# A change to a kernel

A Trainium2 kernel in raw Bass. Each change is traced through the code before it is run; then its result is given, and at the end why.

## The inputs

From the reference program:

~~~python
D_MODEL = 1024
BATCH = 1
SEQ = 256
DEPTH = 2
N_MIXERS = 2
N_MLSTM = (DEPTH + 1) // 2
N_HGRN = DEPTH // 2
CHUNK = 64
M_HEADS = 8
M_DV = D_MODEL // M_HEADS
M_DQK = M_DV // 2
M_QK = M_HEADS * M_DQK
M_V = M_HEADS * M_DV
M_PROJ = 2 * M_QK + 2 * M_V + 2 * M_HEADS
CONV_K = 4
IGATE_CAP = 15.0
HG_EXPAND = 128
HG_HEADS = D_MODEL // HG_EXPAND
HG_DK = HG_EXPAND
HG_DV = D_MODEL // HG_HEADS
HG_PROJ = 2 * HG_HEADS * HG_DK + 2 * D_MODEL
D_FF = 2816
N_EXPERTS = 8
TOP_K = 2
D_FF_EXPERT = D_FF // 2
EPS = 1e-6
NEG = -1e30
F_FLOOR = 1e-30
DEPTH_2 = 1
MEM_LEN = 256
MOBA_HEADS = 8
MOBA_HEAD_DIM = 64
MOBA_BLOCK = 256
MOBA_TOPK = 3
FOX_HEADS = 8
FOX_HEAD_DIM = 64
MEM_HEADS = 4
MEM_HEAD_DIM = 128
Q_BLOCK = 128
ROPE_THETA = 500000.0
ROPE_FRACTION_DIV = 4
N_BRANCHES = 3
D_FF_2 = ((-((-8 * D_MODEL) // 3)) + 255) // 256 * 256
NORM_EPS = 1e-6
MOBA_WIDTH = MOBA_HEADS * MOBA_HEAD_DIM
FOX_WIDTH = FOX_HEADS * FOX_HEAD_DIM
MEM_WIDTH = MEM_HEADS * MEM_HEAD_DIM
def setup_inputs(seed=0):
    out = dict(first_inputs(seed))
    for name, value in second_inputs(seed + 1).items():
        if name != "x":
            out[name + "_2"] = value
    return out
def setup_inputs(seed=0):
    import zlib
    import numpy as np
    out = dict(_drawn_inputs(seed))
    spreads = {}
    factors = {'norm1_w': 3.685,
     'norm2_w': 2.859,
     'm_i_bias': 8.0,
     'm_conv_b': 8.0,
     'm_norm_w': 6.537,
     'h_norm_w': 4.588,
     'g_q_moba_2': 4.199,
     'g_k_moba_2': 5.651,
     'g_q_fox_2': 4.697,
     'g_k_fox_2': 4.615,
     'g_q_mem_2': 8.0,
     'g_k_mem_2': 8.0,
     'g_mem_2': 5.847,
     'b_forget_2': 32.272}
    for name, (base, spread) in spreads.items():
        noise = np.random.default_rng([zlib.crc32(name.encode()), seed]).standard_normal(out[name].shape)
        drawn = base * np.exp(spread * noise) if base else spread * noise
        out[name] = jnp.asarray(drawn.astype(out[name].dtype))
    for name, factor in factors.items():
        out[name] = (out[name] * factor).astype(out[name].dtype)
    return out
~~~

## The kernel

This version passes the check below. Parts that the changes do not touch are left out, as marked.

~~~python
from contextlib import ExitStack
import numpy as np
import concourse.bass as bass
from concourse import mybir
SEQ, D = 256, 1024
KT = D // 128
TT = SEQ // 128
M_HEADS, M_DQK, M_DV = 8, 64, 128
M_QK, M_V = M_HEADS * M_DQK, M_HEADS * M_DV
H_HEADS, H_D = 8, 128
D_FF, N_EXPERTS = 2816, 8
D_GROUP = D_FF // 2
# ... lines 13 to 24 left out
C_ID, C_CAUSAL, C_CAUSALT, C_COS, C_SIN, C_FOX, C_RANK, C_LEVEL = 0, 128, 256, 384, 400, 416, 434, 448
# ... lines 26 to 67 left out
M_BEFORE = "wwaawwwwwwawawaa"
# ... lines 69 to 121 left out
def build(nc, t, out):
# ... lines 123 to 125 left out
    with ctx:
        ctx.enter_context(nc.allow_non_contiguous_dma(reason="small parameters"))
        def sb(name, shape, dt=fp):
            return ctx.enter_context(nc.sbuf_tensor(name, shape, dt))
        def sem(name):
            return ctx.enter_context(nc.semaphore(name))
# ... lines 132 to 134 left out
        X = sb("X", [128, TT, D])
        AH = sb("AH", [128, KT, SEQ], fr)
        AL = sb("AL", [128, KT, SEQ], fr)
# ... lines 138 to 147 left out
        mod = sb("mod", [128, 4, KT])
# ... lines 149 to 153 left out
        with ExitStack() as plain:
            AF = plain.enter_context(nc.sbuf_tensor("AF", [128, KT, SEQ], fp))
            TS = plain.enter_context(nc.sbuf_tensor("TS", [128, TT, D], fp))
# ... lines 157 to 163 left out
        ss, rs = col[:, 0:16], col[:, 16:32]
# ... lines 165 to 176 left out
        scl = col[:, 224:232]
# ... lines 178 to 186 left out
        ada_used = sem("ada_used")
        ada_sum, gate_in, late_gate = sem("ada_sum"), sem("gate_in"), sem("late_gate")
        ps_free = sem("ps_free")
# ... lines 190 to 194 left out
        cleared, ones_set, consts_set = sem("cleared"), sem("ones_set"), sem("consts_set")
        rows_t, vec_set, cond_set = sem("rows_t"), sem("vec_set"), sem("cond_set")
        x_ready, x_part, tile_used, f_high = sem("x_ready"), sem("x_part"), sem("tile_used"), sem("f_high")
        sq_done = sem("sq_done")
        ts_ready, tp_done, a_ready = sem("ts_ready"), sem("tp_done"), sem("a_ready")
# ... lines 200 to 215 left out
        e_gather, e_high, e_in = sem("e_gather"), sem("e_high"), sem("e_in")
# ... lines 217 to 219 left out
        fcum_set, qk_ready, qk_set = sem("fcum_set"), sem("qk_ready"), sem("qk_set")
        fox_set = sem("fox_set")
# ... lines 222 to 227 stand in the diff
            return ap.rearrange("p (i n) -> p i n", i=TT)
        qk = Z[:, 0:2048].rearrange("p (k t) -> p k t", k=KT)
# ... lines 230 to 239 left out
        flatT = TS[:, :, :].rearrange("p i n -> p (i n)")
# ... lines 241 to 320 left out
        def _(sp):
# ... lines 322 to 333 left out
            def m_unit(w, wm, k0, nk, c0, n=512):
                slot = load(w, wm[:, k0:k0 + nk, c0:c0 + n], nk * n, lambda r: r.rearrange("p (k n) -> p k n", k=nk))
                u, _ = w.next_unit()
                w.free_at[slot] = (w_lo, u + 1)
# ... lines 338 to 346 left out
            def m_matrix(w, wm, c0, chunks, kts=KT):
                for c in range(chunks):
                    for k0 in range(0, kts, 4):
                        m_unit(w, wm, k0, 4, c0 + 512 * c)
# ... lines 351 to 428 left out
            sp.dma_start(out_rows[:, :, 0:512], X[:, :, 0:512]).then_inc(out_done, 16)
            for i in range(TT):
                sp.wait_ge(out_ready, i + 2)
                sp.dma_start(out_rows[:, i, 512:D], X[:, i, 512:D]).then_inc(out_done, 16)
            sp.wait_ge(out_done, 48)
        @block.gpsimd
        def _(pool):
            pool.memset(ones[:, :], 1.0).then_inc(ones_set, 1)
# ... lines 437 to 441 left out
        def _(act):
# ... lines 443 to 450 left out
            act.dma_start(X[:, :, :], t["x"][0].rearrange("(i p) n -> p i n", p=128)).then_inc(x_in, 16)
# ... lines 452 to 475 left out
            def root(n, c0=0):
                roots[0] += 1
                act.wait_ge(root_in, roots[0])
                act.activation(rs[:, c0:c0 + n], rs[:, c0:c0 + n], ACT.Sqrt).then_inc(root_out, 1)
            halves_set = [0]
            def second_half(scale, shift=None, split=True):
# ... lines 482 to 485 left out
                for k in range(4):
# ... lines 487 to 489 left out
                    else:
                        ins = act.activation(AF[:, 4 + k, :], src, ACT.Identity, bias=shift[:, 4 + k:5 + k],
                                             scale=scale[:, 4 + k:5 + k])
# ... lines 493 to 496 left out
            def features_high(scale, qs=(0, 1)):
                n = halves_set[0]
                halves_set[0] += qs[-1]
                for q in qs:
                    act.wait_ge(tp_done, FEATURE_TPS[n] - 1 + q)
                    bank = 2 * ((FEATURE_PAIRS[n] - 1 + q) % 4)
                    for k in range(4):
                        kk = 4 * q + k
                        act.activation(AH[:, kk, :], ps[:, bank + k // 2, SEQ * (k % 2):SEQ * (k % 2) + SEQ], ACT.Identity,
                                       scale=scale if isinstance(scale, float) else scale[:, kk:kk + 1]).then_inc(f_high, 1)
# ... lines 507 to 535 left out
            def memory_load():
                act.dma_start(TS[:, :, :], t["mem_2"][0].rearrange("(i p) n -> p i n", p=128)).then_inc(mem_in, 16)
# ... lines 538 to 544 left out
            def memory_high(bank, q):
                for k in range(4):
                    kk = 4 * q + k
                    ins = act.activation(AH[:, kk, :], ps[:, bank + k // 2, SEQ * (k % 2):SEQ * (k % 2) + SEQ], ACT.Identity,
                                         scale=vec[:, V_GMEM + kk:V_GMEM + kk + 1])
# ... lines 550 to 559 left out
            def expert(v, e, tiles, last=False):
# ... lines 561 to 567 left out
                def output(c):
                    act.wait_ge(w_used, first + 12 + 3 * (c + 1))
                    bank = banks[12 + 2 * c]
                    act.activation(e_out_h[:, 0:tiles, 512 * c:512 * c + 512], ps[:, bank:bank + tiles, :],
                                   ACT.Copy).then_inc(e_set, 1)
# ... lines 573 to 579 left out
                for j in range(LEAD, 18 + LEAD):
# ... lines 581 to 597 left out
                    if j == 17:
                        output(0)
                    if j == 18:
                        output(1)
            def two_experts(v, e, last=False):
# ... lines 603 to 608 left out
                def output(x, c):
                    act.wait_ge(w_used, first + 18 * x + 12 + 3 * (c + 1))
                    act.activation(e_out_h[:, x, 512 * c:512 * c + 512], ps[:, banks[E_DOWN[x][c]], :], ACT.Copy)\
                       .then_inc(e_set, 1)
# ... lines 613 to 622 left out
                    act.activation(AH[:, 4 * q:4 * q + 4, :], features_of(banks[E_GATHER[q]], 4, TT), ACT.Copy)\
                       .then_inc(e_high, 1)
                if last:
# ... lines 626 to 631 stand in the diff
                        if j == 3 and x == 0:
                            act.wait_ge(place_tp, e + 1)
                            act.activation(place[:, :, :].rearrange("p j t -> p (j t)"), ps[:, banks[0], :], ACT.Copy)\
# ... lines 635 to 643 left out
                                next_input(0)
                            hidden_high(x, 2)
                        if j == 17:
# ... lines 647 to 653 stand in the diff
            w = Walk()
            act.wait_ge(x_in, 16)
            act.wait_ge(cleared, 2)
            for i in range(TT):
                act.activation(AF[:, 4 * i:4 * i + 4, :].rearrange("p k t -> p (k t)"), X[:, i, :], ACT.Square,
                               accum_out=ss[:, i:i + 1]).then_inc(sq_done, 1)
            act.dma_start(bias8[0:8, 0:1], t["m_i_bias"].rearrange("o h -> h o")).then_inc(small_in, 16)
            act.dma_start(bias8[32:40, 1:2], t["m_f_bias"].rearrange("o h -> h o")).then_inc(small_in, 16)
# ... lines 662 to 667 stand in the diff
                    if kind == "a":
                        skip_raw(w, 1)
                    else:
                        hi(w)
            take(M_BEFORE[0:1])
            act.dma_start(cst[:, C_ID + 128:], t["shape_consts"][:, C_ID + 128:]).then_inc(cst_in, 16)
            act.wait_ge(mod_set, 1)
            second_half(scl, mod[:, 0, :])
# ... lines 676 to 678 left out
            take(M_BEFORE[1:5])
            act.wait_ge(g_vec, 1)
            act.activation(rows[:, 0, :], rows[:, 0, :], ACT.Tanh, bias=bias8[0:8, 2:3], scale=1.0 / 15.0)
            link(act.activation(rows[:, 3, :], rows[:, 2, :], ACT.Exp, scale=-1.0))
            act.activation(rows[:, 3, :], rows[:, 3, :], ACT.Ln, bias=1.0).then_inc(g_act, 1)
            take(M_BEFORE[5:7])
            act.wait_ge(g_vec, 2)
            act.activation(rows[:, 7, :], rows[:, 7, :], ACT.Exp, scale=-1.0).then_inc(g_act, 1)
            take(M_BEFORE[7:9])
            for q in range(2):
                act.wait_ge(conv_done, q + 1)
                act.activation(qk[:, 4 * q:4 * q + 4, :], qk[:, 4 * q:4 * q + 4, :], ACT.Silu).then_inc(qk_silu, 1)
                take(M_BEFORE[9 + 2 * q:11 + 2 * q])
            def values_out(c):
# ... lines 693 to 699 left out
                act.sem_inc(ps_free, 1)
# ... lines 701 to 703 left out
            def output_gate(c):
                act.wait_ge(w_used, 10 + 2 * c)
                act.activation(og[:, :, 512 * c:512 * c + 512], ps[:, 6:8, :], ACT.Tanh, scale=0.5).then_inc(ogs_set, 1)
                act.wait_ge(ogs_set, c + 1)
                act.sem_inc(ps_free, 1)
# ... lines 709 to 718 left out
            for slot in range(M_HEADS + 1):
                if slot in (3, 7):
                    output_gate(slot // 4)
                if slot < M_HEADS:
# ... lines 723 to 727 left out
                    act.activation(em[:, h % 2, 256:384], ps[:, bank, 256:384], ACT.Exp, bias=gcol[:, 1, h:h + 1],
                                   scale=-1.0).then_inc(m_exp, 1)
# ... lines 730 to 791 left out
            def forget_out(c):
# ... lines 793 to 797 left out
                act.activation(hk[:, cut].rearrange("p (b n) -> p b n", b=2), src, ACT.Sigmoid, scale=-1.0).then_inc(u_free, 1)
                act.wait_ge(u_free, 2 * c + 1)
                act.wait_ge(h_vec, 2)
                for k in range(4 * c, 4 * c + 4):
                    one = slice(SEQ * k, SEQ * k + SEQ)
                    ins = act.activation(flatA[:, one], flatA[:, one], ACT.Identity, bias=lbc[:, k:k + 1],
                                         scale=lbc[:, 8 + k:9 + k])
# ... lines 805 to 842 left out
            def normed_high(c):
# ... lines 844 to 846 left out
                for k in range(4):
                    kk = 4 * c + k
                    act.activation(HH[:, kk, :], ps[:, bank + k // 2, SEQ * (k % 2):SEQ * (k % 2) + SEQ], ACT.Identity,
                                   scale=vec[:, V_HNORM + kk:V_HNORM + kk + 1]).then_inc(n_high, 1)
# ... lines 851 to 923 left out
            def memory_out(c):
# ... lines 925 to 927 left out
                act.sem_inc(ps_free, 1)
# ... lines 929 to 949 left out
            def block_out(j):
# ... lines 951 to 953 left out
                act.sem_inc(ps_free, 1)
            def transposed_out(n):
# ... lines 956 to 961 left out
                act.sem_inc(ps_free, 1)
# ... lines 963 to 967 left out
            def fox_rows():
                act.wait_ge(fcum_set, 1)
                for h in range(A_HEADS):
                    ins = act.activation(fox_l[:, h, :], fcum, ACT.Identity, bias=cst[:, C_FOX + 10 + h:C_FOX + 11 + h],
                                         scale=cst[:, C_FOX + 2 + h:C_FOX + 3 + h])
# ... lines 973 to 1001 left out
            def gate(u):
# ... lines 1003 to 1007 left out
                act.sem_inc(ps_free, 1)
# ... lines 1009 to 1028 left out
        def _(pe):
            w = Walk()
            stage = [0]
            def pair(w):
                p, bank = w.next_pair()
                at_least(pe, ps_free, p - 3)
                return bank
# ... lines 1036 to 1058 left out
            def m_unit(w, bank, k0, nk, kts, sh=AH, sl=AL, s0=0, n=512, tiles=TT, t0=0, between=lambda: None,
                       by_tile=False):
                u, h = w.next_unit()
                if sh is AH:
                    input_half(k0 // 4)
                pe.wait_ge(w_lo, u + 1)
                wh = whi[:, h, 0:nk * n].rearrange("p (k n) -> p k n", k=nk)
                wl = wlo[:, h, 0:nk * n].rearrange("p (k n) -> p k n", k=nk)
                for i in range(tiles):
                    for k in range(nk):
                        kk = k0 + k
                        cut = slice(128 * (t0 + i), 128 * (t0 + i + 1))
                        ins = three(ps[:, bank + i, 0:n], sh[:, s0 + kk, cut], sl[:, s0 + kk, cut], wh[:, k, :], wl[:, k, :],
                                    kk == 0, kk == kts - 1)
                    if i == 0:
                        between()
                        if by_tile:
                            ins.then_inc(tile_used, 1)
                ins.then_inc(w_used, 1)
            def m_matrix(w, chunks, by_tile=False):
                for c in range(chunks):
                    bank = pair(w)
                    for k0 in (0, 4):
                        m_unit(w, bank, k0, 4, KT, by_tile=by_tile and c == chunks - 1 and k0 == 4)
            def keep_busy(w, n, bank=None):
                if bank is None:
                    at_least(pe, ps_free, w.pair - 3)
                    bank = 2 * w.pb
                for _ in range(n):
                    pe.matmul(ps[:, bank, 0:SEQ], ident, ones[:, :], start=True, stop=True)
            def transposes(w, before=0):
                stage[0] += 1
                keep_busy(w, before)
                for q in range(2):
                    pe.wait_ge(ts_ready, 2 * stage[0] - 1 + q)
                    bank = pair(w)
                    for k in range(4):
                        for i in range(TT):
                            ins = pe.transpose(ps[:, bank + k // 2, SEQ * (k % 2) + 128 * i:SEQ * (k % 2) + 128 * (i + 1)],
                                               TS[:, i, 512 * q + 128 * k:512 * q + 128 * (k + 1)], ident)
                    ins.then_inc(tp_done, 1)
# ... lines 1100 to 1138 left out
            def memory_transposes(q, bank):
                pe.wait_ge(ts_ready, 2 * stage[0] + 1 + q)
# ... lines 1141 to 1145 left out
            def expert(w, e, tiles, last=False):
# ... lines 1147 to 1160 left out
                for c, (_, n) in enumerate(E_COLS):
                    for first in (True, False):
                        bank = pair(w)
                        for k0 in (0, 4):
                            if c == 0 and first:
                                pe.wait_ge(e_in, 2 * e + k0 // 4 + 1)
# ... lines 1167 to 1198 left out
                if last:
                    pe.wait_ge(e_in, 2 * e + 4)
            def two_experts(w, e, last=False):
# ... lines 1202 to 1220 left out
                for x in range(2):
# ... lines 1222 to 1224 left out
                    for c, (_, n) in enumerate(E_COLS):
                        gu_bank = pair(w)
                        for up in range(2):
                            for k0 in (0, 4):
                                if x == 0 and c == 0 and not up:
                                    pe.wait_ge(e_in, 2 * e + k0 // 4 + 1)
# ... lines 1231 to 1246 left out
                    for k0, nk in KS:
                        pe.wait_ge(e_hidden, 6 * e + 3 * x + 1 + k0 // 4)
                        m_unit(w, bank, k0, nk, FT, HH, HL, tiles=1, t0=x)
# ... lines 1250 to 1252 left out
                    for k0, nk in KS:
# ... lines 1254 to 1259 left out
                        m_unit(w, bank, k0, nk, FT, HH, HL, tiles=1, t0=x)
                if not last:
                    gather(w, TT, (1,))
# ... lines 1263 to 1287 stand in the diff
            t_unit(w, bank)
            pe.wait_ge(small_in, 4 * 16)
            for k in range(KT):
# ... lines 1291 to 1296 left out
            m_matrix(w, 1)
# ... lines 1298 to 1304 left out
            m_matrix(w, 1)
# ... lines 1306 to 1329 left out
            def m_gate_half(n):
                c, k0, i = n // 4, 4 * (n // 2 % 2), n % 2
                if i == 0:
                    if k0 == 0:
                        p, _ = w.next_pair()
                        if c:
                            pe.wait_ge(ps_free, p)
# ... lines 1337 to 1352 left out
            for slot in range(M_HEADS + 1):
# ... lines 1354 to 1359 left out
                if slot == M_HEADS - 1:
                    p, _ = w.next_pair()
                    pe.wait_ge(ps_free, p)
                    pe.wait_ge(ada_used, 16)
# ... lines 1364 to 1367 left out
            stage[0] += 1
            head_banks = pair(w), pair(w)
            def normed_half(q):
                bank = head_banks[q]
                for k in range(4):
                    for i in range(TT):
                        ins = pe.transpose(ps[:, bank + k // 2, SEQ * (k % 2) + 128 * i:SEQ * (k % 2) + 128 * (i + 1)],
                                           TS[:, i, 512 * q + 128 * k:512 * q + 128 * (k + 1)], ident)
                ins.then_inc(tp_done, 1)
            pe.wait_ge(hn_half, 1)
            normed_half(0)
            first_bank = pair(w)
            pe.wait_ge(ps_free, PAIR_HEADS)
# ... lines 1381 to 1390 stand in the diff
            sum_bank = pair(w)
            ada_cols(sum_bank, 0, acc[:, 1, :], 1024, 8)
            ada_cols(sum_bank, 8, acc[:, 2, :], 0, 8).then_inc(ada_sum, 1)
            transposes(w, 8)
            keep_busy(w, 4)
            new_input()
            assert w.pair == PAIR_FFN
            def second_gate():
                pe.wait_ge(ada_used, 29)
# ... lines 1400 to 1402 left out
            pe.wait_ge(ada_used, 32)
            ada_cols(pair(w), 0, acc[:, 0, :], 0, 16).then_inc(ada_sum, 1)
            transposes(w, 12)
            keep_busy(w, 4)
# ... lines 1407 to 1455 left out
            def gate_sums(c):
                n = H_STEPS.index((c, "g"))
                pe.wait_ge(l_free[n % 2], n // 2)
                pe.wait_ge(ada_used, 40 + 8 * c)
                sums, n0 = ((acc[:, 1, :], 0), (late_sums, 1024))[c]
                ada_rows(h_step_bank(n), sums, n0).then_inc(l_mm, 1)
            def column_sums(c):
                n = H_STEPS.index((c, "c"))
                pe.wait_ge(l_free[n % 2], n // 2)
                pe.wait_ge(ada_used, 40 + 8 * c)
# ... lines 1466 to 1479 left out
            for u in range(16):
                j = u // 2
                if u % 2 == 0:
                    pe.wait_ge(ps_free, PAIR_LEVELS - 3 + min(j, 1))
# ... lines 1484 to 1488 left out
                if u == 0:
                    pe.wait_ge(ps_free, PAIR_LEVELS)
# ... lines 1491 to 1526 left out
            keep_busy(w, 4)
# ... lines 1528 to 1532 left out
            keep_busy(w, 11)
            def experts(tiles):
                with pe.Fori(0, N_EXPERTS - 1) as e:
                    expert(w.after_groups(e, E_PAIRS), e, tiles)
                expert(w.after_groups(N_EXPERTS - 1, E_PAIRS), N_EXPERTS - 1, tiles, True)
            with pe.If(crowd > 0):
                experts(TT)
            with pe.Else():
                with pe.Fori(0, N_EXPERTS // 2 - 1) as e:
                    two_experts(w.after_groups(2 * e, E_PAIRS_2 // 2), e)
# ... lines 1543 to 1549 stand in the diff
                pe.wait_ge(ts_ready, 2 * stage[0] - 1 + q)
                bank = pair(w)
                for k in range(4):
                    for i in range(TT):
                        ins = pe.transpose(ps[:, bank + k // 2, SEQ * (k % 2) + 128 * i:SEQ * (k % 2) + 128 * (i + 1)],
                                           TS[:, i, 512 * q + 128 * k:512 * q + 128 * (k + 1)], ident)
                ins.then_inc(tp_done, 1)
            m_unit(w, bank, 4, 4, KT, between=lambda: mixed_transposes(0))
            mixed_transposes(1)
            keep_busy(w, 3)
# ... lines 1560 to 1570 left out
            for j in range(7):
                bank = pair(w)
                m_unit(w, bank, 0, 4, KT)
                if j >= 2:
                    qk_transposes(j - 2)
                m_unit(w, bank, 4, 4, KT)
# ... lines 1577 to 1586 left out
            pe.wait_ge(ps_free, w.pair)
# ... lines 1588 to 1645 left out
            def stream_half(u, i):
                kind, b, c, k0 = ATT_UNITS[u]
                if i == 0:
                    if kind == "b":
                        pe.wait_ge(t_y, 4 * b + 4)
                    if k0 == 0:
                        p, _ = w.next_pair()
                        pe.wait_ge(ps_free, p if u < ATT_INSIDE else p - 2)
# ... lines 1654 to 1685 left out
            pe.wait_ge(ps_free, w.pair)
            keep_busy(w, 3)
            pe.wait_ge(ts_ready, 2 * 8)
# ... lines 1689 to 1706 left out
        def _(dve):
            steps = [0]
            def link_count(n):
                dve.sem_inc(vec_step, n)
# ... lines 1711 to 1717 left out
            def free(w, ins):
                w.next_pair()
                ins.then_inc(ps_free, 1)
                dve.wait_ge(ps_free, w.pair)
# ... lines 1722 to 1732 left out
            def ada_unit(w, sums, k):
# ... lines 1734 to 1740 left out
                ins.then_inc(ada_used, 1)
                w.ada += 1
            def ada_two(w, sums, m):
# ... lines 1744 to 1751 left out
                dve.scalar_tensor_tensor(sums, two[:, 1, :], cond[:, 2 * m + 1:2 * m + 2], sums, ALU.mult, ALU.add)\
                   .then_inc(ada_used, 1)
                w.ada += 1
            def root(n, width, c0=0, first=None, whole=True):
# ... lines 1756 to 1762 left out
                dve.wait_ge(root_out, counts["root"])
# ... lines 1764 to 1768 left out
            counts = dict(half=0, set=0, high=0, root=0, sq=0, ts=0, tp=0, a=0)
            def row_scales(by_parts, whole=True):
                counts["sq"] += 2
                dve.wait_ge(sq_done, counts["sq"])
                if by_parts:
                    first = nt[:, 2:4]
                    link(dve.tensor_scalar(first, ss[:, 0:2], 1.0 / D, EPS, ALU.mult, ALU.add))
                    counts["sq"] += 2
                    dve.wait_ge(sq_done, counts["sq"])
                    root(2, D, first=first, whole=whole)
                else:
                    root(2, D, whole=whole)
            def normalise(src, by_parts=False):
                row_scales(by_parts, False)
                for q in range(2):
                    for i in range(TT):
                        cut = slice(512 * q, 512 * q + 512)
                        ins = dve.tensor_scalar(TS[:, i, cut], src[:, i, cut], rs[:, i:i + 1], nt[:, i:i + 1], ALU.mult, ALU.mult)
                    ins.then_inc(ts_ready, 1)
                counts["ts"] += 2
            def features_low(w, scale, qs=(0, 1), frees=(1, 1)):
                for q in qs:
                    counts["tp"] += 1
                    bank = bank_of(w)
                    for k in range(4):
                        kk = 4 * q + k
                        dve.wait_ge(f_high, counts["high"] + 2 * (k // 2) + 2)
                        ins = dve.scalar_tensor_tensor(AL[:, kk, :], ps[:, bank + k // 2, SEQ * (k % 2):SEQ * (k % 2) + SEQ],
                                                       scale if isinstance(scale, float) else scale[:, kk:kk + 1],
                                                       AH[:, kk, :].bitcast(fp), ALU.mult, ALU.subtract)
                    counts["high"] += 4
                    ins.then_inc(a_ready, 1)
                    counts["a"] += 1
                    dve.wait_ge(a_ready, counts["a"])
                    w.next_pair()
                    if frees[q]:
                        dve.sem_inc(ps_free, frees[q])
# ... lines 1806 to 1816 stand in the diff
                        assert w.pair == FEATURE_PAIRS[counts["half"] - 1]
                        w.next_pair()
                        dve.sem_inc(ps_free, 1)
                        if split:
                            dve.tensor_tensor(AL[:, 4:8, :], AF[:, 4:8, :], AH[:, 4:8, :].bitcast(fp), ALU.subtract)\
                               .then_inc(a_ready, 1)
                            counts["a"] += 1
                        continue
                    dve.wait_ge(tp_done, counts["tp"])
                    bank = bank_of(w)
                    for k in range(4):
                        kk = 4 * q + k
                        src = ps[:, bank + k // 2, SEQ * (k % 2):SEQ * (k % 2) + SEQ]
                        if shift is None:
                            ins = dve.tensor_scalar(AF[:, kk, :], src, scale[:, kk:kk + 1], None, ALU.mult)
                        else:
                            ins = dve.tensor_scalar(AF[:, kk, :], src, scale[:, kk:kk + 1], shift[:, kk:kk + 1],
                                                    ALU.mult, ALU.add)
                    free(w, ins)
                    if not split:
                        continue
                    half_ = slice(4 * q, 4 * q + 4)
                    link(dve.tensor_copy(AH[:, half_, :], AF[:, half_, :]))
                    dve.tensor_tensor(AL[:, half_, :], AF[:, half_, :], AH[:, half_, :].bitcast(fp), ALU.subtract)\
                       .then_inc(a_ready, 1)
                    counts["a"] += 1
                if not split:
                    dve.sem_inc(a_ready, 2)
                    counts["a"] += 2
                dve.wait_ge(a_ready, counts["a"])
            def norm_scale(scale_cols, norm_cols):
                link(dve.scalar_tensor_tensor(scl, scale_cols, 1.0, norm_cols, ALU.add, ALU.mult))
            def residual(w, c, used, gate=None, tile=None, s=None):
# ... lines 1850 to 1852 left out
                if tile is None:
                    dve.wait_ge(w_used, used)
                    if gate is None:
                        free(w, dve.tensor_tensor(X[:, :, cut], X[:, :, cut], ps[:, bank:bank + 2, :], ALU.add))
                        if s is not None:
                            dve.sem_inc(s, 1)
# ... lines 1859 to 1881 left out
                dve.sem_inc(ps_free, 1)
# ... lines 1883 to 1916 left out
            def groups(w, gate, tiles, s, side=lambda e, j: None, last=False, between=lambda: None,
                       hidden_out=lambda: None):
                first_unit, done = w.unit - LEAD, w.hidden
                for e in range(2):
# ... lines 1921 to 1923 left out
                    if e == 0:
# ... lines 1925 to 1928 left out
                        between()
# ... lines 1930 to 1937 left out
            dve.memset(col[:, :], 0.0).then_inc(cleared, 1)
            dve.memset(vx[:, :, :, 128:129].rearrange("p i h o -> p (i h) o"), 1.0)
            dve.wait_ge(cleared, 2)
# ... lines 1941 to 1952 stand in the diff
                        ada_unit(w, acc[:, 1, :], w.ada - 8)
                    elif kind == "a":
# ... lines 1955 to 1965 stand in the diff
            dve.wait_ge(cst_in, 32)
            dve.tensor_copy(identb[:, :], ident)
# ... lines 1968 to 1974 left out
            take(M_BEFORE[4:6])
# ... lines 1976 to 1982 left out
            take(M_BEFORE[6:7])
            def convolve(q):
# ... lines 1985 to 1999 left out
                dve.sem_inc(conv_done, 1)
# ... lines 2001 to 2009 left out
            dve.sem_inc(ps_free, 1)
# ... lines 2011 to 2032 left out
            def norm_heads(c):
                counts["sq"] += 1
                dve.wait_ge(sq_done, counts["sq"])
# ... lines 2036 to 2057 left out
            dve.sem_inc(heads_done, 1)
# ... lines 2059 to 2061 left out
            norm_heads(1).then_inc(ts_ready, 2)
# ... lines 2063 to 2078 left out
            dve.sem_inc(mod_set, 1)
# ... lines 2080 to 2090 left out
            dve.sem_inc(p2_set, 1)
# ... lines 2092 to 2140 left out
            def heads_out(c):
# ... lines 2142 to 2144 left out
                dve.tensor_copy(TS[:, :, 512 * c:512 * c + 512], ps[:, bank:bank + 2, :]).then_inc(head_out, 1)
                dve.wait_ge(head_out, M_HEADS + c + 1)
                dve.sem_inc(l_free[n % 2], 1)
            def heads_norm(c):
                counts["sq"] += 1
                dve.wait_ge(sq_done, counts["sq"])
# ... lines 2151 to 2156 left out
            def heads_gate(c):
                dve.wait_ge(u_free, 7 + c)
                cut = slice(512 * c, 512 * c + 512)
                dve.tensor_tensor(TS[:, :, cut], TS[:, :, cut], og[:, :, cut], ALU.mult).then_inc(n_ts, 1)
            def normed_low(c):
# ... lines 2162 to 2171 left out
                dve.sem_inc(l_free[n % 2], 1)
# ... lines 2173 to 2243 left out
            dve.sem_inc(heads_done, 1)
# ... lines 2245 to 2318 left out
            def memory_norm(j, at=(12, 13)):
                m, y, s = ms[:, 0:2], rs[:, 0:2], nt[:, 0:2]
                if j == 8:
                    counts["sq"] += 2
                    dve.wait_ge(sq_done, counts["sq"])
# ... lines 2324 to 2326 left out
                if j == 11:
                    dve.wait_ge(root_out, counts["root"])
# ... lines 2329 to 2332 left out
                if j in at:
# ... lines 2334 to 2337 left out
                    ins.then_inc(ts_ready, 1)
                    counts["ts"] += 1
            def memory_low(bank, q):
# ... lines 2341 to 2345 left out
                ins.then_inc(e_in, 1)
# ... lines 2347 to 2350 left out
            def expert_low(v, n, tiles, last=False):
                for q in range(2):
# ... lines 2353 to 2356 left out
                    else:
                        dve.tensor_tensor(low, features_of(bank_of(v), 4, tiles), high.bitcast(fp), ALU.subtract).then_inc(e_in, 1)
                    v.next_pair()
                    dve.wait_ge(e_in, n + q + 1)
                    dve.sem_inc(ps_free, 1)
            def expert(v, e, tiles, last=False):
                first = v.unit - LEAD
                def product(c):
# ... lines 2365 to 2373 left out
                    dve.sem_inc(ps_free, 2)
                def split(c):
# ... lines 2376 to 2382 left out
                    dve.sem_inc(ps_free, 1)
                def output_low(c):
                    dve.wait_ge(e_set, 2 * e + c + 1)
                    bank = bank_of(v)
                    cut = slice(512 * c, 512 * c + 512)
                    dve.tensor_tensor(e_out_l[:, 0:tiles, cut], ps[:, bank:bank + tiles, :],
                                      e_out_h[:, 0:tiles, cut].bitcast(fp), ALU.subtract).then_inc(e_low, 1)
                    v.next_pair()
                    dve.wait_ge(e_low, 2 * e + c + 1)
                    dve.sem_inc(ps_free, 1)
                def add_back(c):
# ... lines 2394 to 2400 left out
                    ins.then_inc(ps_free, 1)
                for j in range(LEAD, 18 + LEAD):
# ... lines 2403 to 2405 left out
                    if j == 3:
                        dve.wait_ge(place_set, e + 1)
                        v.next_pair()
                        dve.sem_inc(ps_free, 1)
# ... lines 2410 to 2416 left out
                    if j == 10:
                        product(1)
                        split(0)
                    if j == 13:
                        product(2)
                        split(1)
                    if j == 14:
                        expert_low(v, 2 * e + 2, tiles, last)
                        split(2)
                    if j == 17:
                        output_low(0)
                    if j == 18:
# ... lines 2429 to 2434 stand in the diff
                first = v.unit - LEAD
                banks = [2 * ((v.pb + i) % 4) for i in range(E_PAIRS_2)]
                def product(x, c):
# ... lines 2438 to 2443 left out
                    dve.sem_inc(ps_free, 2 if (x, c) == (1, 0) else 1)
                def split(x, c):
# ... lines 2446 to 2451 left out
                    if c != 1:
                        dve.sem_inc(ps_free, 2 if c == 0 else 1)
                def output_low(x, c):
                    dve.wait_ge(e_set, 4 * e + 2 * x + c + 1)
                    cut = slice(512 * c, 512 * c + 512)
# ... lines 2457 to 2463 stand in the diff
                    cut = slice(512 * c, 512 * c + 512)
                    for i in range(TT):
                        ins = dve.scalar_tensor_tensor(Y[:, i, cut], ps[:, bank + i, :], gate_cur[:, i, x:x + 1], Y[:, i, cut],
                                                       ALU.mult, ALU.add)
                    ins.then_inc(ps_free, 1)
                def next_low(q):
                    dve.wait_ge(e_high, 2 * e + 2 + q + 1)
                    if last:
                        memory_low(banks[E_GATHER[q]], q)
                        dve.wait_ge(e_in, 2 * e + 2 + q + 1)
                        if q == 0:
                            dve.sem_inc(ps_free, 1)
                        return
                    low, high = (a[:, 4 * q:4 * q + 4, :] for a in (AL, AH))
                    dve.tensor_tensor(low, features_of(banks[E_GATHER[q]], 4, TT), high.bitcast(fp), ALU.subtract)\
                       .then_inc(e_in, 1)
                    dve.wait_ge(e_in, 2 * e + 2 + q + 1)
                    dve.sem_inc(ps_free, 1)
                for x in range(2):
                    for j in range(LEAD, 18 + LEAD):
# ... lines 2484 to 2491 left out
                        if x == 0 and j == 3:
                            dve.wait_ge(place_set, e + 1)
                            dve.sem_inc(ps_free, 1)
# ... lines 2495 to 2501 left out
                        if j == 10:
                            product(x, 1)
                            split(x, 0)
                        if j == 13:
                            product(x, 2)
                            split(x, 1)
                        if j == 14:
                            if x:
                                next_low(0)
                            split(x, 2)
                        if j == 17:
# ... lines 2513 to 2521 stand in the diff
            choose_first()
            dve.wait_ge(g_act, 3)
# ... lines 2524 to 2535 left out
            base, before = steps[0], dict(counts)
            def one_expert(e, last=False):
                steps[0] = base + e * LINKS
                dve.wait_ge(ps_free, w.pair + e * E_PAIRS)
                expert(w.after_groups(e, E_PAIRS), e, TT, last)
            def one_pair(e, last=False):
                steps[0] = base + e * LINKS
                dve.wait_ge(ps_free, w.pair + e * E_PAIRS_2)
                two_experts(w.after_groups(2 * e, E_PAIRS_2 // 2), e, last)
            with dve.If(crowd > 0):
                with dve.Fori(0, N_EXPERTS - 1) as e:
                    one_expert(e)
                one_expert(N_EXPERTS - 1, True)
                links = steps[0]
            with dve.Else():
                counts.update(before)
                with dve.Fori(0, N_EXPERTS // 2 - 1) as e:
# ... lines 2553 to 2558 left out
            dve.wait_ge(ps_free, w.pair)
            dve.tensor_tensor(X[:, :, 0:512], X[:, :, 0:512], Y[:, :, 0:512], ALU.add).then_inc(x_ready, 1)
            for i in range(TT):
                link(dve.tensor_tensor(Y[:, i, 512:D], Y[:, i, 512:D], GB[:, 1, 512:D], ALU.mult))
                dve.tensor_tensor(X[:, i, 512:D], X[:, i, 512:D], Y[:, i, 512:D], ALU.add).then_inc(x_ready, 1)
# ... lines 2564 to 2602 left out
            def norm_block(n):
                blk, g0, dh = NORMED[n][:3]
                counts["sq"] += 1
                dve.wait_ge(sq_done, counts["sq"])
# ... lines 2607 to 2720 left out
            dve.sem_inc(ts_ready, 2)
# ... lines 2722 to 2747 left out
~~~

## The check

Each version is built for the chip and then run in the instruction-level simulator with its race detector on. The run must end, and the outputs must be finite and agree with the reference within bounds. A version can fail by a data race, a semaphore race, a deadlock, NaN or inf, wrong values, a read of memory that it has not written, or a refusal by the build. The simulator fills memory that was never written with NaN and refuses most reads of bytes that still belong to an earlier tile. The race detector takes semaphore waits and drains, with what follows from them, as order. Queue order serves between TensorE's matmuls and transposes, except in the row-tile case below; on another engine it does not order a compute instruction's write after an earlier compute instruction's read, whatever the distance. It also counts as data races, when nothing orders them, two engines on one PSUM bank and 32-partition quadrant, reads included; two matmuls from different row tiles of one tiling mode into one bank and quadrant; and two Pool instructions in which different Q7 cores both read or both write the same 16 partitions, the cores being counted from each operand's start partition. A wait on an engine's compute instruction covers its earlier compute instructions. Most reads of SBUF or PSUM bytes last written under another tensor's name are refused, padding included.

## Change 1, to the kernel above

~~~diff
--- before.py
+++ after.py
@@ -222,6 +222,7 @@
         t_s, t_max, t_exp, t_p, t_tp, t_pt, t_o, t_y = (sem("t_s"), sem("t_max"), sem("t_exp"), sem("t_p"),
                                                         sem("t_tp"), sem("t_pt"), sem("t_o"), sem("t_y"))
         g_tanh = sem("g_tanh")
+        first_scale, memory_set = sem("first_scale"), sem("memory_set")
         root_in, root_out = sem("root_in"), sem("root_out")
         out_ready, out_done = sem("out_ready"), sem("out_done")
         def tok(ap):
@@ -626,6 +627,8 @@
                     memory_load()
                 for x in range(2):
                     for j in range(LEAD, 18 + LEAD):
+                        if last and x and j == 19:
+                            output(x, 1)
                         hi(v, E_JOBS[j % 18])
                         if last and x == 0:
                             memory_norm(j)
@@ -647,7 +650,7 @@
                             output(x, 0)
                         if j == 18 and last and x:
                             next_input(1)
-                        if j == 19:
+                        if j == 19 and not (last and x):
                             output(x, 1)
                 if not last:
                     next_input(1)
@@ -662,6 +665,13 @@
             act.dma_start(wsm[:, :, 0:8], m_in[:, :, M_GATES:M_GATES + 8]).then_inc(small_in, 16)
             act.dma_start(wsm[:, :, 32:40], m_in[:, :, M_GATES + 8:M_GATES + 16]).then_inc(small_in, 16)
             root(2)
+            act.wait_ge(first_scale, 1)
+            act.wait_ge(rows_t, 1)
+            for q in range(2):
+                for i in range(TT):
+                    cut = slice(512 * q, 512 * q + 512)
+                    ins = act.activation(TS[:, i, cut], X[:, i, cut], ACT.Identity, scale=rs[:, i:i + 1])
+                ins.then_inc(ts_ready, 1)
             skip_raw(w, 8)
             def take(order):
                 for kind in order:
@@ -1263,25 +1273,27 @@
                 put_back(pair(w), 1, 1)
                 if last:
                     pe.sem_inc(ps_free, N_EXPERTS * E_PAIRS - N_EXPERTS // 2 * E_PAIRS_2)
-                    pe.wait_ge(e_in, 2 * e + 4)
+                    pe.wait_ge(e_in, 2 * e + 3)
             pe.wait_ge(cst_in, 16)
             pe.wait_ge(c_in, 16)
             bank = pair(w)
             ada_bank = pair(w)
             pe.transpose(ps[:, ada_bank + 1, 0:8], TS[V_C:V_C + 8, 1, 0:128], cst[V_C:V_C + 8, C_ID + V_C:C_ID + V_C + 8])\
               .then_inc(c_tp, 1)
+            pe.wait_ge(ones_set, 1)
+            keep_busy(w, 28)
             pe.wait_ge(rows_in, 11 * 16)
             pe.transpose(ps[:, bank, 0:128], TS[:, 1, 0:128], ident)
             pe.transpose(ps[:, bank + 1, 0:96], TS[0:96, 1, 128:256], cst[0:96, C_ID:C_ID + 96]).then_inc(rows_t, 1)
-            pe.wait_ge(ones_set, 1)
-            keep_busy(w, 4)
-            for n in (5, 6, 7):
-                pe.wait_ge(ada_used, n)
-                keep_busy(w, 4)
+            keep_busy(w, 12)
+            pe.wait_ge(ada_used, 5)
+            keep_busy(w, 6)
+            transposes(w)
+            pe.wait_ge(ada_used, 7)
+            keep_busy(w, 4, ada_bank + 1)
             pe.wait_ge(ada_used, 8)
             ada_cols(ada_bank, 0, acc[:, 0, :], 0, 16).then_inc(ada_sum, 1)
-            transposes(w)
-            keep_busy(w, 8)
+            keep_busy(w, 14)
             new_input()
             gate_bank = pair(w)
             bank = pair(w)
@@ -1381,10 +1393,10 @@
             keep_busy(w, 7, first_bank)
             new_input()
             m_unit(w, first_bank, 0, 4, KT)
+            pe.wait_ge(ts_ready, 2 * stage[0])
+            normed_half(1)
             second_bank = pair(w)
             m_unit(w, second_bank, 0, 4, KT)
-            pe.wait_ge(ts_ready, 2 * stage[0])
-            normed_half(1)
             m_unit(w, first_bank, 4, 4, KT)
             m_unit(w, second_bank, 4, 4, KT, by_tile=True)
             pe.wait_ge(ada_used, 20)
@@ -1543,7 +1555,10 @@
                 two_experts(w.after_groups(N_EXPERTS - 2, E_PAIRS_2 // 2), N_EXPERTS // 2 - 1, True)
             w = w.after_groups(N_EXPERTS, E_PAIRS)
             stage[0] += 2
-            m_matrix(w, 1)
+            bank = pair(w)
+            m_unit(w, bank, 0, 4, KT)
+            pe.wait_ge(memory_set, 1)
+            m_unit(w, bank, 4, 4, KT)
             bank = pair(w)
             m_unit(w, bank, 0, 4, KT)
             def mixed_transposes(q):
@@ -1806,11 +1821,10 @@
                 if qs[-1]:
                     assert w.pair == FEATURE_PAIRS[counts["half"]] + 1
                     counts["half"] += 1
-            def to_features(w, scale, shift=None, split=True, between=lambda: None):
+            def to_features(w, scale, shift=None, split=True):
                 for q in range(2):
                     counts["tp"] += 1
                     if q:
-                        between()
                         counts["half"] += 1
                         counts["set"] += 1
                         dve.wait_ge(half_set, counts["set"])
@@ -1941,12 +1955,15 @@
             dve.wait_ge(cond_set, 1)
             for k in range(KT):
                 ada_unit(w, acc[:, 0, :], k)
+                if k == 4:
+                    row_scales(False)
+                    dve.sem_inc(first_scale, 1)
+                    counts["ts"] += 2
             dve.wait_ge(rows_t, 1)
             dve.tensor_copy(vec[:, :], ps[:, 0, 0:128]).then_inc(vec_set, 1)
             free(w, dve.tensor_copy(adab[:, :], ps[:, 1, 0:96]))
             dve.wait_ge(vec_set, 1)
             dve.tensor_scalar(vec[:, V_MNORM:V_MNORM + 8], vec[:, V_MNORM:V_MNORM + 8], 0.5, None, ALU.mult)
-            normalise(X)
             def take(order):
                 for kind in order:
                     if kind == "a" and w.ada < 16:
@@ -1955,11 +1972,12 @@
                         ada_two(w, acc[:, 2, 0:D], w.ada - 16)
                     else:
                         lo(w)
+            take(M_BEFORE[0:1])
             dve.wait_ge(ada_sum, 1)
             columns(w, 0, 0, 0)
             norm_scale(mod[:, 1, :], vec[:, V_NORM1:V_NORM1 + 8])
             dve.sem_inc(mod_set, 1)
-            to_features(w, scl, mod[:, 0, :], between=lambda: take(M_BEFORE[0:1]))
+            to_features(w, scl, mod[:, 0, :])
             dve.wait_ge(small_in, 4 * 16)
             link(dve.tensor_scalar(bias8[0:8, 2:3], bias8[0:8, 0:1], 1.0 / 15.0, None, ALU.mult))
             take(M_BEFORE[1:4])
@@ -2429,6 +2447,7 @@
                         add_back(0)
                         output_low(1)
                 if last:
+                    dve.sem_inc(memory_set, 1)
                     gated(0)
                 add_back(1)
             def two_experts(v, e, last=False):
@@ -2457,7 +2476,8 @@
                     dve.tensor_tensor(e_out_l[:, x, cut], ps[:, banks[E_DOWN[x][c]], :], e_out_h[:, x, cut].bitcast(fp),
                                       ALU.subtract).then_inc(e_low, 1)
                     dve.wait_ge(e_low, 4 * e + 2 * x + c + 1)
-                    dve.sem_inc(ps_free, 2 if last and x and c else 1)
+                    if not (last and x and c):
+                        dve.sem_inc(ps_free, 1)
                 def add_back(x, c):
                     dve.wait_ge(e_back, 4 * e + 2 * x + c + 1)
                     bank = banks[E_BACK[x][c]]
@@ -2513,9 +2533,11 @@
                             output_low(x, 0)
                         if j == 18:
                             add_back(x, 0)
+                            output_low(x, 1)
                             if last and x:
                                 next_low(1)
-                            output_low(x, 1)
+                                dve.sem_inc(memory_set, 1)
+                                dve.sem_inc(ps_free, 2)
                 if not last:
                     next_low(1)
                     add_back(1, 1)
~~~

### Trace

1. Hunks in order.
 - New semaphores `first_scale` and `memory_set`.
 - ACT `two_experts`: for `last and x`, `output(x, 1)` moves ahead of `hi` at j 19; the later call is excluded for that case.
 - ACT preamble: after `root(2)`, ACT writes TS from X and `rs` and increments `ts_ready`.
 - PE `two_experts`: the last `e_in` wait falls from 2e+4 to 2e+3.
 - PE preamble: `keep_busy` is regrouped, and `transposes(w)` moves before `ada_cols`.
 - PE: `normed_half(1)` moves before `second_bank`.
 - PE after the experts: `m_matrix(w, 1)` is unrolled, with `memory_set` between its halves.
 - DVE `to_features`: `between` goes.
 - DVE preamble: `row_scales(False)` runs at k 4, `normalise(X)` goes, and `take(M_BEFORE[0:1])` moves before `ada_sum`.
 - DVE `expert`: `memory_set` is incremented.
 - DVE `two_experts`: `output_low(x, 1)` precedes `next_low(1)`, and the final two frees move to the end.

2. TS in the preamble. Could ACT overwrite the staged parameter rows? PE reads them in the `c_tp` transpose and in the two transposes ending in `.then_inc(rows_t, 1)`. ACT has `act.wait_ge(rows_t, 1)`, and a wait on PE covers its earlier instructions. PE waited `rows_in` 11*16 and `c_in` first, so the loads are ordered too. X is covered by `x_in`. TS is written and read under its own name, and all 1024 columns of both tiles are filled (q 0..1, i 0..1). Closed.

3. The value of the scale. Old `normalise` called `row_scales(by_parts, False)` and multiplied by both `rs` and `nt`. The new call `row_scales(False)` leaves `whole=True`, so `root(2, D, whole=True)` should leave the finished factor in `rs`, and ACT multiplies by `rs` alone. The last lines of `root` are left out. The `whole` argument agrees with this use, and nothing printed contradicts it.

4. Is `dve.sem_inc(first_scale, 1)` a completion signal? The Trainium skill's PSUM page warns that a sequencer-only increment may fire before earlier engine work completes. It is safe only if `root` ends with a wait, and those lines are left out. Other small dependent results on DVE are wrapped in `link`, and a whole `rs` meant for following DVE instructions needs one there. The printed lines give no failure.

5. Counts. Removed `normalise` added sq 2 and ts 2; the new code adds sq 2 in `row_scales` and `counts["ts"] += 2`. ACT supplies `ts_ready` 1 and 2, and PE at stage 1 waits for 1 and 2. The next DVE increments come after features that depend on `tp_done`, so no wait can be met by another source.

6. Cycle in the preamble? DVE runs `ada_unit` 0..4 and then needs ACT's squares and `root(2)`. ACT needs `root_in`, then `first_scale` and `rows_t`. PE reaches `rows_t` without `ts_ready` or `ada_used`. PE waits `ada_used` 5 (given by k = 4), then `ts_ready`, then 7 and 8, which DVE gives after `first_scale`. In the old code `cond_set` and `rows_t` already preceded the first `root_in`, so neither depends on ACT passing `root`. No cycle.

7. Banks in the preamble. The pairs are 0 (banks 0, 1), 1 (banks 2, 3), then the transposes in banks 4 and 6. `keep_busy(w, 28)`, 12 and 6 run with pb 2, writing bank 4, which nobody reads yet. `keep_busy(w, 4, ada_bank + 1)` overwrites bank 3, which held the c transpose. DVE waits `cond_set` before any `ada_unit`, so `ada_used` 7 implies that this read is over. `keep_busy(w, 14)` has pair 4, waits `ps_free` 1 and writes bank 0. That free rides on the `adab` copy, which follows the `vec` copy on the same engine, and a wait covers both. `ident` and `ones` are covered by `cst_in` and `ones_set`.

8. DVE `take(M_BEFORE[0:1])` is kind "w", so `lo(w)`. ACT's `hi` for it precedes ACT's `mod_set` wait, so DVE waiting for it before `mod_set` closes no loop. PE's `ada_sum` needs only `ada_used` 8. `take` is defined above the call. The unit order is the same.

9. `normed_half(1)` earlier. It writes `head_banks[1]`, already granted, and its increment is still the second `tp_done` of that stage. It now precedes the first `second_bank` unit. Could `ts_ready` depend on that unit? Its source is `norm_heads(1).then_inc(ts_ready, 2)`, whose printed wait is `sq_done`; lines around it are left out. The unit order is unchanged, and no printed dependence runs back to the second unit.

10. End of `two_experts`, e = 3. ACT at j 18 does `next_input(1)`, then at j 19 `output(1, 1)`, which waits on the last down unit, first+36. That unit's halves were made at j 17, so delaying `hi` at 19 cannot block it. DVE at j 18 does `add_back(1,0)`, `output_low(1,1)` (waits `e_set` 16), then `next_low(1)` (waits `e_high`, already signalled), `memory_set`, and two frees. The old order gave 2 frees at the same end point, so totals agree.

11. Does the shorter wait on PE expose a bank? With p the next pair, non-last order takes `gather(w, TT, (1,))` as p-2 and `put_back(1,1)` as p-1, so the memory half in `banks[E_GATHER[1]]` is p-2. Pairs p-3 and p-4 are the down(1,1) output and `put_back(1,0)`, in an order left out. Pair p reuses p-4 after `ps_free` p-3. That value is reached after `add_back(1,0)`, with 2+1 frees outstanding. If p-4 is `put_back(1,0)`, it is freed. If it is down(1,1), `put_back(1,1)` on PE needs `e_out_l`, hence that bank's reads. Pair p+2, the memory bank, comes after `memory_set`. No collision found.

12. Operands there. `m_unit` k0 0 reads AH/AL 0..3: `e_in` 2*3+3 = 9 is `memory_low` q 0, which DVE runs after `e_high`. k0 4 waits `memory_set`, incremented after `dve.wait_ge(e_in, 2 * e + 2 + q + 1)` = 10. In the crowded branch PE keeps `e_in` 18, and DVE increments `memory_set` once after `expert_low` waited for it. Each branch increments exactly once.

13. Forecast. The riskiest new accesses are ACT's write of TS, closed by `act.wait_ge(rows_t, 1)`, and PE's early half unit, closed by `e_in` 9 plus `memory_set`. What remains open is the end of `root` and the lines around `norm_heads`. No fault follows from the printed lines, so a pass is expected.

Verdict before the run: it passes the check (chance of passing: 82 in 100).

### Result

The version passed the check.

## Why change 1 passed

A near version deadlocked:

~~~text
DeadlockException: Deadlock detected!
simulate(): machine quiescent with 8 timeline(s) still parked — deadlock:
  The program has branches, so an instruction said to be still to come may never run.
  Core 0: PE is stuck at I-8494 (EventSemaphore, just before kernel.py:1047): e_in (Sem181) is 10 and must be >= 18. DVE I-11943 (TensorTensor, kernel.py:2376) would have added 1, but DVE has gone past it and it hasn't run.
  Core 0: ACT is stuck at I-2026 (Activation, kernel.py:469): w_used (Sem108) is 217 and must be >= 218. PE I-8518 (Matmult, kernel.py:1049) would add 1, but comes 24 instructions after I-8494, where PE is stuck; 56 more instructions would add to it.
[cut]
~~~

From that version to this one:

~~~diff
--- before.py
+++ after.py
@@ -223,5 +223,5 @@
                                                         sem("t_tp"), sem("t_pt"), sem("t_o"), sem("t_y"))
         g_tanh = sem("g_tanh")
-        first_scale = sem("first_scale")
+        first_scale, memory_set = sem("first_scale"), sem("memory_set")
         root_in, root_out = sem("root_in"), sem("root_out")
         out_ready, out_done = sem("out_ready"), sem("out_done")
@@ -1558,5 +1558,5 @@
             bank = pair(w)
             m_unit(w, bank, 0, 4, KT)
-            pe.wait_ge(e_in, 2 * N_EXPERTS + 2)
+            pe.wait_ge(memory_set, 1)
             m_unit(w, bank, 4, 4, KT)
             bank = pair(w)
@@ -2448,4 +2448,5 @@
                         output_low(1)
                 if last:
+                    dve.sem_inc(memory_set, 1)
                     gated(0)
                 add_back(1)
@@ -2536,4 +2537,5 @@
                             if last and x:
                                 next_low(1)
+                                dve.sem_inc(memory_set, 1)
                                 dve.sem_inc(ps_free, 2)
                 if not last:
~~~

The easiest place to break is the wait before PE's second unit after the `If`/`Else`. Both branches reach it, but they leave `e_in` at different counts. `expert` runs eight times and signals two halves each, plus two before: its last wait, `2 * e + 4` at e = 7, is 18. `two_experts` runs four times, and its last wait in `next_low(1)`, `2 * e + 2 + q + 1` at e = 3, is 10.

The near version waited after the branch with `pe.wait_ge(e_in, 2 * N_EXPERTS + 2)`, that is 18. Its message shows `e_in` at 10 and required to be 18; the DVE increment it names was passed without running, likely the one in `expert_low` of the branch not taken. ACT's `w_used` wait follows from PE being parked.

Here `memory_set` rises once in either branch, so `pe.wait_ge(memory_set, 1)` is met on both. It also keeps the data order: in `two_experts` it follows `next_low(1)`, whose `dve.wait_ge(e_in, 2 * e + 2 + q + 1)` waits for the written second half; in `expert` it follows the `e_in` wait in `expert_low`. In the original kernel each branch held its own `e_in` wait of `2 * e + 4`. The rule comes from the code and the message: the value that a wait after a join requires must be reached on every branch.

On a chip. No chip run of this version is shown, and a pass in the simulator leaves that open.

The trace in hindsight. The forecast was right. Step 12 decided it: it counted `e_in` 9 and 10 for the paired branch, 18 for the crowded one, and found `memory_set` raised once in each. One premise was too narrow: step 8 says that `ada_sum` needs only `ada_used` 8, but PE now runs `transposes(w)` first, so it also needs `ts_ready` 1 and 2; ACT gives both before its `hi` for that unit, so no loop closes. Step 3 (how `root` finishes `rs`), step 4 (whether `root` ends with a wait), step 9 (lines around `norm_heads`) and step 11 (order of pairs p-3 and p-4) rested on left-out lines. The pass settles these for the simulated run: no race, stale value or deadlock arose there. Step 12 counted both branches, but the near version's message shows only the paired branch running; whether the crowded branch was run is not shown.

To carry over. When a wait is moved from inside runtime branches to after their join, recount the semaphore's final value on each branch; if the totals differ, check that the waited value is reached on all of them and only after the guarded write.
